# A change to a kernel

A Trainium2 kernel in raw Bass. Each change is traced through the code before it is run; then its result is given, and at the end why.

## The inputs

From the reference program:

~~~python
D_MODEL = 1024
BATCH = 1
SEQ = 1024
DEPTH = 1
DEC_BATCH = 1
DEC_SEQ = 512
PAST_LEN = 128
MLA_HEADS = 4
MLA_NOPE = 128
MLA_ROPE = 64
MLA_VDIM = 128
MLA_Q_LORA = 256
MLA_KV_LORA = 128
MLA_WIDTH = MLA_HEADS * MLA_VDIM
MLA_SCALE = (MLA_NOPE + MLA_ROPE) ** -0.5
ROPE_BASE = 10000.0
Q_BLOCK = 128
POOL_WINDOWS = (2, 4, 8, 16)
POOL_GROUPS = len(POOL_WINDOWS)
POOL_WIDTH = D_MODEL // 4
POOL_GROUP_DIM = POOL_WIDTH // POOL_GROUPS
GLA_HEADS = 4
GLA_WIDTH = D_MODEL // 4
GLA_KEY = GLA_WIDTH // 2
GLA_DK = GLA_KEY // GLA_HEADS
GLA_DV = GLA_WIDTH // GLA_HEADS
GLA_GATE_RANK = 16
GLA_GATE_NORM = 16.0
GLA_CHUNK = 64
MIX_WIDTH = MLA_WIDTH + POOL_WIDTH + GLA_WIDTH
NORM_EPS = 1e-6
IN_SIZES = (MLA_Q_LORA, MLA_KV_LORA, MLA_ROPE, MLA_WIDTH,
            POOL_WIDTH, POOL_WIDTH,
            GLA_KEY, GLA_KEY, GLA_WIDTH, GLA_GATE_RANK, GLA_GATE_RANK, GLA_WIDTH)
IN_COLS = sum(IN_SIZES)
IN_SPLITS = tuple(int(v) for v in np.cumsum(IN_SIZES)[:-1])
def setup_inputs(seed: int = 0) -> dict:
    key = jax.random.key(seed)
    ks = jax.random.split(key, 20)
    f32 = jnp.float32
    def nrm(k, shape, fan_in):
        return jax.random.normal(k, shape, f32) * (fan_in ** -0.5)
    def gain(k, shape):
        return 1.0 + 0.02 * jax.random.normal(k, shape, f32)
    return {
        "x_prompt": jax.random.normal(ks[0], (BATCH, SEQ, D_MODEL), f32),
        "x_sample": jax.random.normal(ks[1], (DEC_BATCH, DEC_SEQ, D_MODEL), f32),
        "norm_g": gain(ks[2], (DEPTH, D_MODEL)),
        "w_in": nrm(ks[3], (DEPTH, D_MODEL, IN_COLS), D_MODEL),
        "q_norm_g": gain(ks[4], (DEPTH, MLA_Q_LORA)),
        "w_uq": nrm(ks[5], (DEPTH, MLA_Q_LORA, MLA_HEADS * (MLA_NOPE + MLA_ROPE)), MLA_Q_LORA),
        "kv_norm_g": gain(ks[6], (DEPTH, MLA_KV_LORA)),
        "w_ukv": nrm(ks[7], (DEPTH, MLA_KV_LORA, MLA_HEADS * (MLA_NOPE + MLA_VDIM)), MLA_KV_LORA),
        "w_pool": nrm(ks[8], (DEPTH, POOL_GROUPS, POOL_GROUP_DIM, POOL_GROUP_DIM), POOL_GROUP_DIM),
        "pool_scale": gain(ks[9], (DEPTH, POOL_WIDTH)),
        "gk_up_fwd": nrm(ks[10], (DEPTH, GLA_GATE_RANK, GLA_KEY), GLA_GATE_RANK),
        "gk_bias_fwd": 0.1 * jax.random.normal(ks[11], (DEPTH, GLA_KEY), f32),
        "gk_up_bwd": nrm(ks[12], (DEPTH, GLA_GATE_RANK, GLA_KEY), GLA_GATE_RANK),
        "gk_bias_bwd": 0.1 * jax.random.normal(ks[13], (DEPTH, GLA_KEY), f32),
        "gla_norm_g": gain(ks[14], (DEPTH, GLA_DV)),
        "w_out": nrm(ks[15], (DEPTH, MIX_WIDTH, D_MODEL), MIX_WIDTH),
        "final_norm_g": gain(ks[16], (D_MODEL,)),
    }
def setup_inputs(seed=0):
    import zlib
    import numpy as np
    out = dict(_drawn_inputs(seed))
    spreads = {}
    factors = {'norm_g': 4.099,
     'q_norm_g': 34.569,
     'kv_norm_g': 31.957,
     'pool_scale': 85.51,
     'gk_up_fwd': 2.953,
     'gk_bias_fwd': 34.724,
     'gk_up_bwd': 2.968,
     'gk_bias_bwd': 35.704,
     'gla_norm_g': 200.0,
     'final_norm_g': 23.486}
    for name, (base, spread) in spreads.items():
        noise = np.random.default_rng([zlib.crc32(name.encode()), seed]).standard_normal(out[name].shape)
        drawn = base * np.exp(spread * noise) if base else spread * noise
        out[name] = __import__('jax').numpy.asarray(drawn.astype(out[name].dtype))
    for name, factor in factors.items():
        out[name] = (out[name] * factor).astype(out[name].dtype)
    return out
~~~

## The kernel

This version passes the check below. Parts that the changes do not touch are left out, as marked.

~~~python
from contextlib import ExitStack
from dataclasses import dataclass
import concourse.bass as bass
from concourse import mybir
F32 = mybir.dt.float32
F32R = mybir.dt.float32r
ALU = mybir.AluOpType
ACT = mybir.ActivationFunctionType
AX_X = mybir.AxisListType.X
P = 128
D_MODEL = 1024
SEQS = ((0, 1024), (1024, 512))
NT = 1536
TILES = NT // P
# ... lines 15 to 26 left out
HEADS = 4
# ... lines 28 to 1482 left out
LAST_HEAD = (HEADS - 1) * TILES
SPREAD_PAIRS = LAST_HEAD // 2
TURN_LAG = 2
VALUES_AT = tuple(2 * p + 8 for p in range(SPREAD_PAIRS - 2)) + (39, 41, 42, 44, 45, 47, 49, 51)
LATE_OUTPUTS = SPREAD_PAIRS - 2
OUTPUT_AT = tuple(m + (2 if p < LATE_OUTPUTS else 1) for p, m in enumerate(VALUES_AT))
# ... lines 1489 to 1499 left out
def turn_order():
# ... lines 1501 to 1504 left out
    for m in range(STEPS + TURN_LAG):
# ... lines 1506 to 1508 left out
        if m - TURN_LAG >= LAST_HEAD:
# ... lines 1510 to 1518 left out
def score_bank(m):
    return 2 * (m % 3 if m < LAST_HEAD else (m - LAST_HEAD) % 2)
# ... lines 1521 to 1526 left out
def pair_at(m, steps):
    return [p for p in range(PAIRS) if steps[p] == m]
# ... lines 1529 to 1537 left out
def phase_mla_attend(nc, cx, block, front, rope_dram, gates_dram, mix_dram, spread_dram, w_out_dram, w_out_loaded, gate_loaded, mix_loaded, psum,
                     ident, keep):
    with ExitStack() as mem:
# ... lines 1541 to 1589 left out
        def weights_slot(m):
            return m % 2 if m < LAST_HEAD else (m - LAST_HEAD) % SLOTS
# ... lines 1592 to 1632 left out
        def _(pool):
# ... lines 1634 to 1637 left out
            for m in range(LAST_HEAD):
# ... lines 1639 to 1643 left out
            for i, k in enumerate(W_OUT_ORDER):
# ... lines 1645 to 1662 left out
                if k >= 4:
                    pool.wait_ge(w_out_loaded[i % 2], 16 * (i // 2) + 16)
                    if i == 0:
                        pool.wait_ge(scores_done, LAST_HEAD)
                    for half in range(2):
                        nc.gpsimd.tensor_copy(keep.w_out_hi[k][half][:, :], keep.w_out[k][:, half * BLK:(half + 1) * BLK])\
                          .then_inc(w_hi_set, 1)
                for half in range(2):
                    cols = slice(half * BLK, (half + 1) * BLK)
                    if k >= 4:
                        pool.wait_ge(w_hi_set, 2 * i + half + 1)
                    else:
                        pool.wait_ge(scalar_copied, scalar_copy_of(k))
                    nc.gpsimd.tensor_tensor(keep.w_out_lo[k][:, cols], keep.w_out[k][:, cols],
                                            keep.w_out_hi[k][half][:, :].bitcast(F32), ALU.subtract).then_inc(w_split, 1)
        @block.scalar
        def _(act):
            def turn_mix_gates():
                act.wait_ge(first_step, 1)
                gates = keep.gate_first[:, 4:KT, :]
                nc.scalar.activation(gates, gates, ACT.Tanh, scale=0.5).then_inc(gate_turned, 1)
            def turn_heads_gates():
                act.wait_ge(first_step, 4)
                gates = keep.gate_first[:, 0:4, :]
                nc.scalar.activation(gates, gates, ACT.Tanh, scale=0.5).then_inc(gate_opened, 1)
            def split_first():
                act.wait_ge(first_step, 3)
                act.wait_ge(gate_turned, 1)
                nc.scalar.activation(keep.first_hi[:, :, :], keep.mix_first[:, :, :], ACT.Copy).then_inc(scalar_copied, 1)
            def copy_w_hi(k):
                i = W_OUT_ORDER.index(k)
                act.wait_ge(w_out_loaded[i % 2], 16 * (i // 2) + 16)
                act.wait_ge(values_done, SPREAD_PAIRS)
                for half in range(2):
                    done = nc.scalar.activation(keep.w_out_hi[k][half][:, :], keep.w_out[k][:, half * BLK:(half + 1) * BLK],
                                                ACT.Copy)
                done.then_inc(scalar_copied, 1)
            def split_heads():
                act.wait_ge(gated, 2)
                act.wait_ge(scores_done, STEPS)
                nc.scalar.activation(keep.heads_hi[:, 0, 0:4, :], keep.mixed[:, :, 0:P], ACT.Copy).then_inc(m_hi_ready, 2)
            def project(h, b):
                act.wait_ge(turned, QUERY_END[h, b])
                if h >= 2:
                    act.wait_ge(scores_done, TILES * (h - 2) + 4 * b + 4)
                nc.scalar.activation(q_hi[:, h % 2, b * BLK:(b + 1) * BLK], psum[:, query_bank(h, b), :],
                                     ACT.Copy).then_inc(turned_hi_ready, 1)
            for b in range(TB):
                project(0, b)
            def exponentials(m):
                tile, _, count = QUERY_TILES[m % TILES]
                banks = slice(score_bank(m), score_bank(m) + count // 4)
                act.wait_ge(bias_ready, m + 1)
                if 2 <= m < LAST_HEAD + 2:
                    act.wait_ge(transposed, m - 1)
                if m == LAST_HEAD + 2:
                    act.wait_ge(spread_stored[0], 8 * LAST_HEAD)
                if m >= LAST_HEAD + SLOTS:
                    act.wait_ge(turned, TILE_END[m - SLOTS])
                nc.scalar.activation(weights[:, weights_slot(m), 0:count * P].rearrange("p (a k) -> p a k", k=BLK),
                                     psum[:, banks, :], ACT.Exp, bias=bias[:, m:m + 1],
                                     scale=keep.q_scale[:, tile:tile + 1], accum_out=total[:, m:m + 1])\
                  .then_inc(exp_done, 1)
            def store_spread(m):
                count, p = keys_of(m), m // 2
                act.wait_ge(transposed, m + 1)
                if m % 2 == 0 and p >= 3:
                    act.wait_ge(spread_loaded[p % 3], 64 * (p // 3))
                act.dma_start(spread_dram[count][p % 3, m % 2], spread[m % 2][:, 0:count]).then_inc(spread_stored[m % 2], 16)
            def take_high(m):
                p = m // 2
                if m == 0:
                    for tb in range(TB):
                        act.wait_ge(front.rope_stored[tb], 64)
                act.wait_ge(spread_loaded[p % 3], 64 * (p // 3) + 64)
                nc.scalar.activation(turned_hi[slot_of(p)][:, portion(m)], turned_lo[slot_of(p)][:, portion(m)].bitcast(F32),
                                     ACT.Copy).then_inc(spread_hi_ready, 1)
            def take_turned(tile):
                p = tile // 2
                if tile % 2 == 0:
                    act.wait_ge(values_done, before_in_slot(p))
                for n, item in turned_banks(tile):
                    act.wait_ge(turned, item)
                    nc.scalar.activation(by_key(turned_hi, p)[:, 4 * n:4 * n + 4, (tile % 2) * P:(tile % 2 + 1) * P],
                                         psum[:, 4 + item % 2, :].rearrange("p (k q) -> p k q", k=4),
# ... lines 1748 to 1769 stand in the diff
                    turn_mix_gates()
                if m == HEADS_GATES_STEP:
                    turn_heads_gates()
                if m == SPLIT_FIRST_STEP:
                    split_first()
                if m in W_HI_BY_SCALAR:
                    copy_w_hi(W_HI_BY_SCALAR[m])
                if m == STEPS:
                    split_heads()
        @block.vector
        def _(dve):
            def project(h, b):
                t = slice(b * BLK, (b + 1) * BLK)
                dve.wait_ge(turned_hi_ready, QUERY_END[h, b])
                nc.vector.tensor_tensor(q_lo[:, h % 2, t], psum[:, query_bank(h, b), :],
                                        q_hi[:, h % 2, t].bitcast(F32), ALU.subtract).then_inc(turned_lo_ready, 1)
            def transpose(m):
                count = keys_of(m)
                dve.wait_ge(exp_done, m + 1)
                if m >= 2:
                    dve.wait_ge(spread_stored[m % 2], 16 * (m // 2))
                nc.vector.transpose(spread[m % 2][:, 0:count].rearrange("p (g j e) -> p j g e", g=4, e=SPREAD),
                                    weights[:, weights_slot(m), 0:count].rearrange("p (j g e) -> p j g e", g=4, e=SPREAD))\
                  .then_inc(transposed, 1)
            def gather(p):
                h, t = p // (2 * TB), (p % (2 * TB)) * PAIR
                dve.wait_ge(output_done, p + 1)
                nc.vector.tensor_copy(share_row[:, p % 2, :], psum[:, 6 + p % 2, PAIR:]).then_inc(gathered, 1)
                dve.wait_ge(gathered, 2 * p + 1)
                nc.vector.tensor_tensor(keep.mixed[:, h, t:t + PAIR], psum[:, 6 + p % 2, :PAIR],
                                        share_row[:, p % 2, :], ALU.mult).then_inc(gathered, 1)
            def take_share(m):
                nc.vector.reciprocal(share[:, m:m + 1], total[:, m:m + 1]).then_inc(share_ready, 1)
            for b in range(TB):
                project(0, b)
            dve.wait_ge(front.root_step, 5)
            dve.wait_ge(front.rope_stored[0], 64)
            for m in range(GATHER_AT[-1] + 1):
                for p in pair_at(m, GATHER_AT):
                    if p < SPREAD_PAIRS:
                        gather(p)
                if m < STEPS:
                    tile, _, count = QUERY_TILES[m % TILES]
                    banks = slice(score_bank(m), score_bank(m) + count // 4)
                    dve.wait_ge(scores_done, m + 1)
                    nc.vector.tensor_reduce(top[:, m:m + 1], psum[:, banks, :], mybir.AxisListType.XY, ALU.max)\
                      .then_inc(top_ready, 1)
                    dve.wait_ge(top_ready, m + 1)
                    nc.vector.tensor_scalar(bias[:, m:m + 1], top[:, m:m + 1], keep.q_scale[:, tile:tile + 1], -1.0,
                                            ALU.mult, ALU.mult).then_inc(bias_ready, 1)
                for p in pair_at(m, GATHER_AT):
                    if p >= SPREAD_PAIRS:
# ... lines 1822 to 1830 stand in the diff
                                            latent_hi[:, p % 2, :].bitcast(F32), ALU.subtract)\
                      .then_inc(latent_lo_ready, 1)
                if LAST_HEAD <= m - TURN_LAG < STEPS:
                    tile = m - TURN_LAG
                    dve.wait_ge(exp_done, tile + 1)
                    take_share(tile)
                    for n, item in turned_banks(tile):
                        dve.wait_ge(turned_hi_ready, item)
                        at = (slice(None), slice(4 * n, 4 * n + 4), slice((tile % 2) * P, (tile % 2 + 1) * P))
                        nc.vector.tensor_tensor(by_key(turned_lo, tile // 2)[at],
                                                psum[:, 4 + item % 2, :].rearrange("p (k q) -> p k q", k=4),
                                                by_key(turned_hi, tile // 2)[at].bitcast(F32), ALU.subtract).then_inc(turned_lo_ready, 1)
                if m == SPLIT_FIRST_STEP:
                    dve.wait_ge(scalar_copied, FIRST_COPY)
                    nc.vector.tensor_tensor(keep.first_lo[:, :, :], keep.mix_first[:, :, :], keep.first_hi[:, :, :].bitcast(F32),
                                            ALU.subtract).then_inc(first_lo_ready, 1)
                if m == STEPS + 1:
                    dve.wait_ge(m_hi_ready, 2)
                    nc.vector.tensor_tensor(keep.heads_lo[:, 0, 0:4, :], keep.mixed[:, :, 0:P], keep.heads_hi[:, 0, 0:4, :].bitcast(F32),
                                            ALU.subtract).then_inc(m_lo_ready, 2)
        @block.tensor
        def _(pe):
            def project(h, b):
                item = QUERY_END[h, b]
                if item > 2:
                    pe.wait_ge(turned_lo_ready, item - 2)
                t = slice(b * BLK, (b + 1) * BLK)
                for k in range(2):
                    mm = product(nc, psum[:, query_bank(h, b), :], keep.w_q_hi[:, h, k, :], keep.w_q_lo[:, h, k, :],
                                 keep.cq_hi[:, k, t], keep.cq_lo[:, k, t], k == 0, k == 1)
                mm.then_inc(turned, 1)
            def scores(m):
                h, g = m // TILES, m % TILES
                tile, first, count = QUERY_TILES[g]
                q = slice(tile * P, (tile + 1) * P)
                if g % 4 == 0:
                    pe.wait_ge(rope_loaded[g // 4], 64 * (h + 1))
                    pe.wait_ge(turned_lo_ready, QUERY_END[h, max(g // 4, 1)])
                if g == 1 and h:
                    pe.wait_ge(turned_lo_ready, QUERY_END[h, 2])
                if m == 2:
                    pe.wait_ge(turned_lo_ready, QUERY_END[0, 2])
                if m >= 3:
                    pe.wait_ge(exp_done, m - 2 if m < LAST_HEAD + 2 else m - 1)
                for n in range(count // 4):
                    k = slice(first * P + n * BLK, first * P + (n + 1) * BLK)
                    out = psum[:, score_bank(m) + n, :]
                    product(nc, out, q_hi[:, h % 2, q], q_lo[:, h % 2, q], keep.ckv_hi[:, k], keep.ckv_lo[:, k], True, False)
                    nc.tensor.matmul(out, q_rope[:, q], keep.k_rope[:, k], start=False, stop=False)
                    mm = nc.tensor.matmul(out, q_rope[:, q], keep.k_rope_lo[:, k], start=False, stop=True)
                mm.then_inc(scores_done, 1)
            def turn(m):
                pe.wait_ge(exp_done, m + 1)
                for n, item in turned_banks(m):
                    pe.wait_ge(turned_lo_ready, item - 2)
                    for k in range(4):
                        mm = nc.tensor.transpose(psum[:, 4 + item % 2, k * P:(k + 1) * P],
                                                 weights[:, weights_slot(m), (4 * n + k) * P:(4 * n + k + 1) * P], ident[:, :])
                    mm.then_inc(turned, 1)
            def values(p):
                _, first, count = QUERY_TILES[(2 * p) % TILES]
                if p >= 2:
                    pe.wait_ge(gathered, 2 * p - 2)
                if p == 0:
                    pe.wait_ge(turned_lo_ready, QUERY_END[1, 2])
                if p < SPREAD_PAIRS:
                    pe.wait_ge(spread_lo_ready, 2 * p + 2)
                    high, low = (part[slot_of(p)][:, 0:2 * count * P].rearrange("p (x j e) -> p x j e", x=8, j=count)
                                 for part in (turned_hi, turned_lo))
                    high, low = ([part[:, :, k, :] for k in range(count)] for part in (high, low))
                else:
                    pe.wait_ge(turned_lo_ready, TILE_END[2 * p + 1])
                    high, low = ([by_key(part, p)[:, k, :] for k in range(count)] for part in (turned_hi, turned_lo))
                for k in range(count):
                    mm = product(nc, psum[:, 6 + p % 2, :PAIR], keep.tokens_hi[:, first + k, :],
                                 keep.tokens_lo[:, first + k, :], high[k], low[k], k == 0, k == count - 1)
                mm.then_inc(values_done, 1)
            def output(p):
                h = p // (2 * TB)
                pe.wait_ge(share_ready, 2 * p + 2)
# ... lines 1911 to 1936 left out
            for m in range(GATHER_AT[-1] + 1):
# ... lines 1938 to 1941 left out
                for p in pair_at(m, VALUES_AT):
                    values(p)
                if LAST_HEAD <= m - TURN_LAG < STEPS:
                    turn(m - TURN_LAG)
                for p in pair_at(m, OUTPUT_AT):
# ... lines 1947 to 2277 left out
~~~

## The check

Each version is built for the chip and then run in the instruction-level simulator with its race detector on. The run must end, and the outputs must be finite and agree with the reference within bounds. A version can fail by a data race, a semaphore race, a deadlock, NaN or inf, wrong values, a read of memory that it has not written, or a refusal by the build. The simulator fills memory that was never written with NaN and refuses most reads of bytes that still belong to an earlier tile.

## Change 1, to the kernel above

~~~diff
--- before.py
+++ after.py
@@ -1748,22 +1748,20 @@
                                          ACT.Copy).then_inc(turned_hi_ready, 1)
             for m in range(GATHER_AT[-1] + 1):
                 turns = LAST_HEAD <= m - TURN_LAG < STEPS
-                if 1 <= m <= LAST_HEAD:
-                    store_spread(m - 1)
                 if turns and not pair_at(m, VALUES_AT):
                     take_turned(m - TURN_LAG)
                 if m < STEPS:
                     exponentials(m)
+                if 1 <= m <= LAST_HEAD:
+                    store_spread(m - 1)
                 for h, b in projected_at(m):
                     project(h, b)
-                if 5 <= m < LAST_HEAD + 5 and not pair_at(m, VALUES_AT):
+                if 5 <= m < LAST_HEAD + 5:
                     take_high(m - 5)
                 for p in pair_at(m, VALUES_AT):
                     act.wait_ge(values_done, p + 1)
                     nc.scalar.activation(latent_hi[:, p % 2, :], psum[:, 6 + p % 2, :PAIR], ACT.Copy)\
                       .then_inc(latent_hi_ready, 1)
-                if 5 <= m < LAST_HEAD + 5 and pair_at(m, VALUES_AT):
-                    take_high(m - 5)
                 if turns and pair_at(m, VALUES_AT):
                     take_turned(m - TURN_LAG)
                 if m == MIX_GATES_STEP:
@@ -1822,9 +1820,9 @@
                         gather(p)
                 for h, b in projected_at(m):
                     project(h, b)
-                if m < LAST_HEAD:
-                    transpose(m)
-                    take_share(m)
+                if 1 <= m <= LAST_HEAD:
+                    transpose(m - 1)
+                    take_share(m - 1)
                 for p in pair_at(m, VALUES_AT):
                     dve.wait_ge(latent_hi_ready, p + 1)
                     nc.vector.tensor_tensor(latent_lo[:, p % 2, :], psum[:, 6 + p % 2, :PAIR],
~~~

### Trace

1. The hunks.
- Hunk 1a (scalar): `store_spread(m - 1)` moves from the head of step m to just after `exponentials(m)`. Touches `transposed`, `spread_loaded`, `spread_stored`, `spread`, `spread_dram`.
- Hunk 1b (scalar): `take_high(m - 5)` now always precedes the `latent_hi` copy. Touches `turned_hi`, `turned_lo`, `values_done`, `spread_hi_ready`.
- Hunk 2 (vector): `transpose` and `take_share` lag one step, m - 1 for m = 1..36. Touches `weights`, `spread`, `total`, `share`, `exp_done`, `transposed`, `share_ready`.

2. Constants. TILES = 12, LAST_HEAD = 36, SPREAD_PAIRS = 18. VALUES_AT[p] = 2p + 8 for p < 16, giving 8, 10, ..., 38, then 39, 41, 42, 44, 45, 47, 49, 51. That is 24 entries, matching 48 steps in pairs. `take_high(n)` handles pair n // 2 in step n + 5.

3. Cycle between `exponentials` and `transpose`? `exponentials(m)` waits `bias_ready >= m + 1` and `transposed >= m - 1`, that is transpose(m - 2), now in vector step m - 1. That transpose waits `exp_done >= m - 1` and `spread_stored[m % 2] >= 16 * ((m - 2) // 2)`, which is store(m - 4), issued in scalar step m - 3. All lie earlier. Step 2: exp(2) needs transpose(0), vector step 1, needing exp(0). Step 37: exp(37) needs `transposed >= 36`, transpose(35), vector step 36. Closed.

4. Cycle at `store_spread(m - 1)`? It waits `transposed >= m`, transpose(m - 1) in vector step m. Ahead of it the vector engine produces bias(m), runs `gather` and `project`; project waits `turned_hi_ready >= QUERY_END[h, b]`. The scalar `project(h, b)` that supplies this count sits in the same step m, after `store_spread(m - 1)`. So in any step 1 <= m <= 36 where `projected_at(m)` is non-empty:
- scalar: `store_spread(m - 1)` waits for transpose(m - 1);
- vector: `project(h, b)` precedes `transpose(m - 1)` and waits for `turned_hi_ready`;
- scalar: the increment of that count follows the blocked store.

Both engines call the same `projected_at(m)` with the same m. The old order had no such loop, since transpose(m - 1) stood in vector step m - 1.

5. Can another increment meet the vector wait? `turned_hi_ready` is incremented in the printed code only by the scalar `project` and `take_turned`. `take_turned` first runs at m - 2 >= 36, step 38, behind the blocked store. The scalar project waits `turned >= QUERY_END[h, b]` and the vector one waits the same number on `turned_hi_ready`, one increment per item. Before the loop the count reaches the three items of head 0. The wait for item (h, b) is therefore met only by that scalar copy.

6. Does `projected_at` fall within 1..36? Its body is left out; the printed waits bound it. `scores(12)` (h = 1, g = 0) waits `turned_lo_ready >= QUERY_END[1, 1]`, so the vector project(1, 1) runs before the vector wait `scores_done >= 13` in step 12: head 1 is projected in steps 0..11, and step 0 has no store. For head 2 the scalar project waits `scores_done >= 4 * b + 4`, and `scores(24)` needs `QUERY_END[2, 1]`, so m <= 23. At step 0, project(2, 1) would wait for `scores_done >= 8`, while scores(3) needs `exp_done >= 1`, and scores(4) needs `exp_done >= 2`, exp(1), which follows in scalar step 1. The passing code therefore cannot hold project(2, 1) at step 0; it lies in 1..23. The cycle of step 4 is reached on every schedule.

7. Hunk 1b: `take_high(m - 5)` ahead of `act.wait_ge(values_done, p + 1)`. Values steps m = 2p + 8 run `take_high(2p + 3)`, pair p + 1, second portion. It writes `turned_hi[slot_of(p + 1)]` while values(p) reads `slot_of(p)`. `slot_of` and the load's waits are left out. The first portion of pair p + 1 was already written at scalar step 2p + 7, ahead of the scalar wait for values(p), so likely the slots must differ; the overwrite is gated by `spread_loaded[p % 3] >= 64 * (p // 3) + 64`. At m = 39, `take_high(34)`, pair 17, first portion, now precedes the wait for values(16); its safety depends on unprinted lines, and step 39 lies beyond the block.

8. `weights` slot m % 2: exp(m) overwrites what transpose(m - 2) read, closed by `transposed >= m - 1`. `spread[m % 2]` reuse is closed by the `spread_stored` wait in `transpose`. `take_share(m - 1)` reads `total` after `dve.wait_ge(exp_done, m)` inside transpose(m - 1). At step 36 share(35) precedes share(36) at step 38, so `share_ready` keeps its order. No new operand or name appears.

9. Ranking. The cycle of steps 4 to 6 is certain and is met at the first step from 1 onward that projects a query block, no later than step 23. No race is shown ahead of it; the doubt at step 39 comes later. The forecast is a deadlock between the scalar `store_spread` and the vector `project`.

Verdict before the run: it deadlocks (chance of passing: 3 in 100).

### Result

The version deadlocked.

~~~text
DeadlockException: Deadlock detected!
simulate(): machine quiescent with 57 timeline(s) still parked — deadlock:
  core 0 I-5151: parked on SemWait { wait: SyncWait { sync_type: semaphore, id: 217, ant_name: Some("a_spread_stored1"), wait_mode: sem_ge_imm, wait_value: Some(16), wait_reg: None }, receive_overhead_ns: 0 }
  core 0 I-5332: parked on SemWait { wait: SyncWait { sync_type: semaphore, id: 221, ant_name: Some("a_spread_hi_ready"), wait_mode: sem_ge_imm, wait_value: Some(1), wait_reg: None }, receive_overhead_ns: 35 }
  core 0 I-5480: parked on SemWait { wait: SyncWait { sync_type: semaphore, id: 215, ant_name: Some("a_transposed"), wait_mode: sem_ge_imm, wait_value: Some(2), wait_reg: None }, receive_overhead_ns: 4 }
[cut]
~~~

## Trying a fix

Step 4 found it, at m = 2: `a_transposed` at 2 is `store_spread(1)`, and `a_spread_stored1` at 16 awaits that store. The message is cut before the vector wait. A repair must run `transpose(m - 1)` before the vector `project`; the store then stays directly behind `exponentials(m)`.

~~~diff
--- before.py
+++ after.py
@@ -1819,9 +1819,9 @@
                     if p >= SPREAD_PAIRS:
                         gather(p)
-                for h, b in projected_at(m):
-                    project(h, b)
                 if 1 <= m <= LAST_HEAD:
                     transpose(m - 1)
                     take_share(m - 1)
+                for h, b in projected_at(m):
+                    project(h, b)
                 for p in pair_at(m, VALUES_AT):
                     dve.wait_ge(latent_hi_ready, p + 1)
~~~

`transpose(m - 1)` needs only `exponentials(m - 1)` and `store_spread(m - 3)`, both in earlier scalar steps, so the store wait of step m is met and the scalar `project` follows. Counts and operands stay as they were. The remaining risk is the earlier `take_high`, above all at step 39; its `spread_loaded` wait likely orders it after the previous use of its slot, but the load's lines are left out. Chance of passing: 87 in 100.

The patched version passed the check.

The run confirms that putting `transpose(m - 1)` first ends the deadlock. It is a cure without a new wait; the vector `project` now stands behind the transpose and `take_share`. "A repair must run" is too strong: the scalar `project` ahead of `store_spread(m - 1)` would break this cycle too (not run). The forecast guessed at left-out lines for the slot order at step 39. The patched version keeps hunk 1b and passed with it; no run tested that hunk alone, the lines that would order step 39 are not printed, and the patched version was not run on a chip.

## Why change 1 failed

The rule comes from the code: no stream may wait on an increment that depends on its own later instruction. Before the change, `transpose(m - 1)` ran in vector step m - 1, ahead of the vector `project` of step m, so the store's wait did not depend on the scalar copy behind it. The Trainium skill, "PSUM — Partial Sum Buffer", states that ScalarE and VectorE queues are strict FIFO, so a chip would hang too (not run).

The trace in hindsight. Step 4 decided it by writing out the cycle, and it holds.

The failing run narrows step 6's bound of 1..23. `store_spread(1)` stands behind `exponentials(2)`, so the vector engine had already produced bias(2), and `transpose(1)` has no spread wait. What held it in step 2 was therefore a projection, although `projected_at` is left out. Step 5 rested on the unprinted `QUERY_END` and `TB`, step 6 on the unprinted `projected_at`, and step 7's "the slots must differ" on the unprinted `slot_of`.

No second fault showed. The doubt at step 39, `take_high(34)` ahead of the wait for values(16), concerns lines that the patched version keeps; the simulator's race detector raised nothing there, and the chip is not run.

To carry over. When a producer is delayed by one loop step in a hand-synchronised kernel, list every wait now ahead of it on its engine and check whether any is fed, directly or through a further engine, by an instruction that stands behind the wait of the producer's consumer.
